# A change to a kernel

A Trainium2 kernel in raw Bass. Each change is traced through the code before it is run; then its result is given, and at the end why.

## The inputs

From the reference program:

~~~python
D_MODEL = 1024
BATCH = 1
SEQ = 1024
DEPTH = 1
DEC_BATCH = 8
DEC_SEQ = 4
PAST_LEN = 1024
PAGE_SIZE = 128
HEAD_DIM = 64
CONV_CH = D_MODEL // 4
CONV_WIDTH = 31
RWKV_HEADS = (3 * D_MODEL // 8) // HEAD_DIM
RWKV_DIM = RWKV_HEADS * HEAD_DIM
ATT_HEADS = (D_MODEL - CONV_CH - RWKV_DIM) // HEAD_DIM
ATT_DIM = ATT_HEADS * HEAD_DIM
MIX_DIM = CONV_CH + RWKV_DIM + ATT_DIM
DECAY_LORA = 64
AAA_LORA = 64
GATE_LORA = 128
CONV_COLS = 2 * CONV_CH
RWKV_COLS = 3 * RWKV_DIM + DECAY_LORA + AAA_LORA + GATE_LORA
ATT_COLS = 3 * ATT_DIM
IN_COLS = CONV_COLS + RWKV_COLS + ATT_COLS
ATT_BLOCK = 128
ATT_BIAS_INIT = -8.0
PEER_HEADS = 8
PEER_DK = 256
N_KEYS = 128
N_EXPERTS = N_KEYS * N_KEYS
PEER_TOPK = 16
PEER_BLOCK = 128
RMS_EPS = 1e-5
LN_EPS = 1e-5
GN_EPS = 64e-5
kernel_name = 'hymba_conv_rwkv7_stickbreak_peer_step'
~~~

The reference program's inputs, by name, type and shape:

~~~text
x_prompt: float32 [1, 1024, 1024]
x_sample: float32 [8, 4, 1024]
cache_k: float32 [1, 80, 128, 6, 64]
cache_v: float32 [1, 80, 128, 6, 64]
state_conv: float32 [1, 8, 30, 256]
state_shift: float32 [1, 8, 1408]
state_wkv: float32 [1, 8, 6, 64, 64]
page_table: int32 [8, 8]
norm1_g: float32 [1, 1024]
w_in: float32 [1, 1024, 3072]
conv_w: float32 [1, 31, 256]
conv_b: float32 [1, 256]
conv_ln_g: float32 [1, 256]
conv_ln_b: float32 [1, 256]
rwkv_mu: float32 [1, 1408]
rwkv_w0: float32 [1, 384]
rwkv_w_up: float32 [1, 64, 384]
rwkv_a0: float32 [1, 384]
rwkv_a_up: float32 [1, 64, 384]
rwkv_g_up: float32 [1, 128, 384]
rwkv_k_k: float32 [1, 384]
rwkv_k_a: float32 [1, 384]
rwkv_r_k: float32 [1, 6, 64]
rwkv_ln_g: float32 [1, 384]
rwkv_ln_b: float32 [1, 384]
att_bias: float32 [1, 6]
w_out: float32 [1, 1024, 1024]
norm2_g: float32 [1, 1024]
peer_w_query: float32 [1, 1024, 2048]
peer_sub_keys: float32 [1, 8, 2, 128, 128]
peer_u: float32 [1, 16384, 1024]
peer_v: float32 [1, 16384, 1024]
final_g: float32 [1024]
~~~

## The kernel

This version passes the check below. Parts that the changes do not touch are left out, as marked.

~~~python
import itertools
import math
from contextlib import ExitStack
import numpy as np
import concourse.bass as bass
from concourse import mybir
F32 = mybir.dt.float32
U32 = mybir.dt.uint32
ALU = mybir.AluOpType
ACT = mybir.ActivationFunctionType
AX = mybir.AxisListType
P = 128
D = 1024
DC = D // P
# ... lines 15 to 18 left out
NBLK = -(-T // P)
# ... lines 20 to 44 left out
PH = 8
TOPK = 16
# ... lines 47 to 53 left out
        self.sem, self.names, self.next = sem, list(names), 0
# ... lines 55 to 58 left out
    def at(self, name, turn=0):
        return turn * len(self.names) + self.names.index(name) + 1
class Chain:
    def __init__(self, eng, sem, base=0):
        self.eng, self.sem, self.base, self.n = eng, sem, base, 0
# ... lines 64 to 84 left out
        ins = nc.tensor.matmul(banks[n % len(banks)][:, c * P:(c + 1) * P], sb.wq[p % SLOTS][:, hc % 2, (4 * j + c) * P:(4 * j + c + 1) * P],
                               sb.keys[:, hc, :], start=True, stop=True)
# ... lines 87 to 96 left out
def project(nc, io, sb):
    with ExitStack() as ctx:
        h = sb.mix[:, :, 0:T]
        sq_x = sb.prc[:, 0:DC, 0:T]
        t_ = lambda name, shape: ctx.enter_context(nc.sbuf_tensor(name, shape, F32))
# ... lines 102 to 110 left out
        lw, aa, cs, before, sq, pw = (temps[:, n, :] for n in range(6))
# ... lines 112 to 119 left out
        sem = lambda name: ctx.enter_context(nc.semaphore(name))
# ... lines 121 to 388 left out
                    V.did(nc.vector.tensor_tensor(before, cs, lw, ALU.subtract), "before")
# ... lines 390 to 550 left out
        sem = lambda name: ctx.enter_context(nc.semaphore(name))
# ... lines 552 to 671 left out
            def at(st, name):
                pe.wait_ge(st.sem, st.at(name))
                pe.sem_inc(sb.passed, 1)
# ... lines 675 to 746 left out
        sem = lambda name: ctx.enter_context(nc.semaphore(name))
# ... lines 748 to 802 left out
                key_kept(nc, None, dve, sb, bk, n)
        @block.scalar
        def _(act):
            def gate(i):
                act.wait_ge(E.sem, E.at(f"gate{i}"))
                for n, (lo, size) in enumerate(pieces):
                    last = nc.scalar.activation(g[:, i, lo:lo + size], b2[n][:, 0:size], ACT.Copy)
                A.did(last, f"gate{i}")
            nc.scalar.activation(sb.prc[:, GA, 1:PW], sb.prc[:, GA, 1:PW], ACT.Sigmoid).then_inc(sig, 1)
            act.wait_ge(V.sem, V.at("centre"))
            A.did(nc.scalar.activation(sq[:, :, :], y, ACT.Square), "sq")
            gate(0)
            act.wait_ge(E.sem, E.at("var"))
            A.did(nc.scalar.activation(sq[:, :, :], b3[:, :, :], ACT.Sqrt, bias=sb.eps[:, 2:3]), "root")
            for n in beside(0):
                key_kept(nc, act, None, sb, bk, n)
            for i in range(1, PR):
                gate(i)
            for n in range(6, WK_EARLY):
                key_kept(nc, act, None, sb, bk, n)
        @block.tensor
        def _(pe):
            def gate(i):
                if i:
                    pe.wait_ge(A.sem, A.at(f"gate{i - 1}"))
                for n, (lo, size) in enumerate(pieces):
                    last = nc.tensor.matmul(b2[n][:, 0:size], g_up[:, i * P:(i + 1) * P], sb.prc[:, GA, 1 + lo:1 + lo + size],
                                            start=True, stop=True)
                E.did(last, f"gate{i}")
            pe.wait_ge(mset, 1)
            E.did(nc.tensor.matmul(b1[:, :, :], m[:, :], y, start=True, stop=True), "mean")
            pe.wait_ge(const_in, 16)
            pe.wait_ge(sig, 1)
            gate(0)
            pe.wait_ge(A.sem, A.at("sq"))
            E.did(nc.tensor.matmul(b3[:, :, :], m[:, :], sq[:, :, :], start=True, stop=True), "var")
            for n in beside(0):
                key_product(nc, pe, sb, bk, n)
            for i in range(1, PR):
                gate(i)
            for n in range(6, WK_EARLY):
                key_product(nc, pe, sb, bk, n)
def peer(nc, io, sb):
    GP, DIAGS = 2, 6
    PAGES = 6
    HN = 2 * KEYS
    LOW = -3.0e38
    LEAD = 2
    GR = P // NS
    TURNS = (NBLK - 1) * PH + PH // GR
    HT = P // 2
    NK = NPG + 1
    HQ = AH * DS
    last = lambda b: b == NBLK - 1
    rows_of = lambda b: NS if last(b) else P
    GROUPS = TOPK // GP
    at_pick = lambda t, k: t * TOPK + k
    at_group = lambda t, q: t * GROUPS + q
    after = lambda t: at_pick(t + 1, 0)
    last_turn = lambda b: min(PH * b + PH, TURNS) - 1
    rows = [slice(r * HT, (r + 1) * HT) for r in range(2)]
    SUMS = lambda b: 2 if last(b) else 4
    Z, LOGIT, SOFT, REST, DIFF, OUT, KEEP = 0, 9, 10, 10, 12, 12, 21
    K_PAGES, V_PAGES = (-4, -3, -2, -1, 0, 1, 5, 6), (7, 8, 9, 10, 11, 12, 17, 18)
    CLOSE, X, SPREAD, H2, TURN, H2T = 24, 33, 34, 35, 35, 38
    EARLY, LATE, BEATS = 5, 38, 64
    STREAMED, W_OUT = tuple(range(3)), DC - 3 + 1
    CLOSED_IN = (0, 5, 6, 1, 7, 3, 2, 4)
    S_SCAN, S_TURN = 9, DB - 2
    ATTENDED = NBLK - 1
    items_of = lambda b: AH * (b + 1)
    units_of = lambda b: -(-items_of(b) // 4)
    unit_at = lambda b, u: sum(units_of(n) for n in range(b)) + u
    length_of = lambda b: 2 * units_of(b) + 7
    tile_of = lambda b, i: b - i // AH
    SPREAD_FINAL, NORMED = {False: (2, 3), True: (0, 1)}, {False: (2, 6), True: (1, GROUPS - 2)}
    early_seq = lambda b: None if b == 0 else DB - 1 if b == DB - 1 else b - 1
    late_seq = lambda b: DB - 2 if b == DB - 2 else None
    late_att = lambda b: b + 2 if b + 2 < ATTENDED else None
    scans = lambda b: ((1, 1, 1, 1), (2, 0, 25, 1), (2, 1, 43, 1)) if b == 0 else \
# ... lines 883 to 889 stand in the diff
    chunk_at = lambda b, c: (b - FRONT) * CPB + c
    def segments(b, u):
        out = []
        for i in range(4 * u, min(4 * u + 4, items_of(b))):
            if out and out[-1][0] == tile_of(b, i):
                out[-1][3] += 1
            else:
                out.append([tile_of(b, i), i - 4 * u, i % AH, 1])
        return out
    occupants = {n: [] for n in range(PAGES)}
    def occupy(slot, what):
        occupants[slot].append(what)
    k_slot, v_slot = (lambda kt: kt % 3), (lambda kt: 3 + kt % 3)
    page_slot = lambda kind, g: (0, 1, 2, 5, 4, 3)[(NPG * (kind == "sv") + g) % PAGES]
    def occupy_attention(b):
        for kt in reversed(range(b + 1)):
            occupy(k_slot(kt), ("k", b, kt))
            occupy(v_slot(kt), ("v", b, kt))
    def occupy_sequence(s):
        for kind in ("sk", "sv"):
            for g in range(NPG):
                occupy(page_slot(kind, g), (kind, s, g))
    occupy_attention(0)
    occupy_attention(1)
    for p in range(DB):
        if early_seq(p) is not None:
            occupy_sequence(early_seq(p))
        if late_att(p) is not None:
            occupy_attention(late_att(p))
        if late_seq(p) is not None:
            occupy_sequence(late_seq(p))
    GROWN = list(itertools.accumulate(sum(kt > 0 for kt, *_ in segments(b, u)) for b in range(ATTENDED) for u in range(units_of(b))))
    slot_of = {what: slot for slot, all_ in occupants.items() for what in all_}
    turn_of = {what: n for all_ in occupants.values() for n, what in enumerate(all_)}
    with ExitStack() as ctx:
        t_ = lambda name, shape, dt=F32: ctx.enter_context(nc.sbuf_tensor(name, shape, dt))
        sem = lambda name: ctx.enter_context(nc.semaphore(name))
        wk = sb.wk
        rows_at_first = sb.ring[:, 1 + SLOTS:, :].rearrange("p r (c d) -> p (r c) d", d=D)[:, 0:len(STREAMED), :]
        wo_of = lambda b, c: wo[:, c - len(STREAMED) + 1, :] if c not in STREAMED else wo[:, 0, :] if b else rows_at_first[:, c, :]
        u_row = lambda m: sb.ring[:, m % RING, 0:D]
        v_row = lambda m, part, cols: sb.ring[part, m % RING, D + cols.start:D + cols.stop]
        uv_row = lambda m: sb.ring[:, m % RING, :]
        h2, h2t, x1 = t_("p_h2", [P, 2, D]), t_("p_h2t", [P, DC, P]), t_("p_x1", [P, 2, D])
        ident, iota = t_("p_ident", [P, P]), t_("iota", [P, TOPK])
        gain_rows = t_("gain_rows", [P, P])
        gain2, gain3 = gain_rows[0:DC, :], gain_rows[HT:HT + DC, :]
        ident4, ident2 = t_("ident_groups", [P, NS]), t_("ident_halves", [P, HT])
        best, where, wheref = t_("best", [P, 2, TOPK]), t_("where", [P, 2, TOPK], U32), t_("where_f", [P, 2, TOPK])
        cand = t_("cand", [P, TOPK, TOPK])
        top, pos = t_("top", [P, TOPK]), t_("pos", [P, TOPK], U32)
        part, partf = t_("pos_part", [P, 2, TOPK], U32), t_("pos_part_f", [P, 2, TOPK])
        same, pick = t_("same", [P, TOPK, TOPK]), t_("pick", [P, 2, TOPK])
        expert, gate = t_("expert", [P, 4, TOPK], U32), t_("p_gate", [P, 4, TOPK])
        neg, expo, esum = t_("neg_max", [P, 1]), t_("exp_top", [P, TOPK]), t_("exp_sum", [P, 1])
        hid, gel, wgt = t_("hidden", [P, 2, GP]), t_("gelu", [P, 2, GP]), t_("weights", [P, 2, GP])
        diag = t_("diag", [P, DIAGS, HT])
        ssq, rstd = t_("p_ssq", [P, 4]), t_("p_rstd", [P, 1])
        mixb, wo = t_("mix_block", [P, CT, P]), t_("w_out_rows", [P, W_OUT, D])
        cssq, crstd = t_("ssq", [P, 1]), t_("close_rstd", [P, 1])
        page, rows_at = t_("pages_ring", [P, PAGES, ATT]), t_("page_rows", [P, DB * NPG], U32)
        page_of, row = t_("pages", [P, DB * NPG], mybir.dt.int32), t_("row", [P, 1])
        qd, s_att = t_("q_diag", [P, PA, 2, DS]), t_("sample_out", [P, PA, NS])
        s_bias, s_seen, s_cap = t_("s_bias", [P, HQ]), t_("s_seen", [P, DB, HQ]), t_("s_cap", [P, HQ])
        tri, ones = t_("s_tri", [P, P]), t_("s_ones", [P, 1])
        units = t_("att_units", [P, 5 * 512 + (AH + PA) * P])
        cut = lambda lo, size: units[:, lo:lo + size]
        logit, soft = (cut(lo * 512, n * 512).rearrange("p (n q) -> p n q", n=n) for lo, n in ((0, 3), (3, 2)))
        after_, q_block = cut(5 * 512, AH * P).rearrange("p (h q) -> p h q", q=P), cut(5 * 512 + AH * P, PA * P).rearrange("p (i q) -> p i q", q=P)
        att = t_("att_block", [P, PA, P])
        xin, ykept = t_("scan_in", [P, 5 * PR, CH]), t_("scan_y", [P, 2, PR, P])
        na, xd, xl, arb, md = (t_(name, [P, n * PR, CH]) for name, n in (("na", 2), ("xd", 1), ("xl", 1), ("arb", 1), ("md", 1)))
        vk, bt, p4, ra = (t_(name, [P, n * PR, CH]) for name, n in (("vk", 2), ("bt", 1), ("p4", 2), ("ra", 1)))
        smask, of_seq = t_("scan_masks", [P, 5, CH]), t_("of_sequence", [P, DB])
        kr, kh, bh, vs = xin[:, 0:2 * PR, :], xin[:, 2 * PR:3 * PR, :], xin[:, 3 * PR:4 * PR, :], xin[:, 4 * PR:5 * PR, :]
        p2, td, rb, zt, tdt = xin[:, 2 * PR:4 * PR, :], vs, xd[:, :, :], p4[:, 0:PR, :], p4[:, PR:2 * PR, :]
        w_rhs, neg_u = kh, bh
        fin = xin[:, 0:4 * PR, :].rearrange("p (a i h) c -> p a i (h c)", a=2, h=CPB)
        at_state = (3 * NK + NPG) * HQ
        zb, sa, sw, suf = (cut(n * NK * HQ, size * HQ) for n, size in ((0, NK), (1, NK), (2, NK), (3, NPG)))
# ... lines 970 to 988 left out
        score_done, exps_done = sem("score_done"), sem("exps_done")
# ... lines 990 to 999 left out
        C = Steps(sem("choice"), [n + str(side) for side in range(2) for n in ("max_a", "at_a", "left", "max_b", "at_b")]
# ... lines 1001 to 1006 left out
        KA = Steps(sem("close_act"), ["ssq", "root", "t0", "t1"])
# ... lines 1008 to 1179 left out
        def _(pool):
# ... lines 1181 to 1191 left out
            for t in range(TURNS):
                b, h = divmod(t, PH)
                pool.wait_ge(C.sem, C.at("expert", t))
# ... lines 1195 to 1204 left out
        def _(dve):
            def choose(t, piece):
                b, h = divmod(t, PH)
                def step(name, ins):
                    C.did(ins, name)
                    dve.wait_ge(C.sem, C.at(name, t))
# ... lines 1211 to 1213 left out
                if piece == 0:
                    dve.wait_ge(score_done, t + 1)
# ... lines 1216 to 1233 left out
                if piece == 3:
                    step("first", nc.vector.tensor_scalar(part[:, 0, :], pos[:, :], int(math.log2(TOPK)), None, ALU.logical_shift_right))
                    step("second", nc.vector.tensor_scalar(part[:, 1, :], pos[:, :], TOPK - 1, None, ALU.bitwise_and))
                    step("parts_f", nc.vector.tensor_copy(partf[:, :, :], part[:, :, :]))
# ... lines 1238 to 1279 left out
            def close_h2(b):
                dve.wait_ge(KA.sem, KA.at("root", b))
# ... lines 1282 to 1498 left out
            def unit_soft(b, u):
# ... lines 1500 to 1502 left out
                if new:
# ... lines 1504 to 1506 left out
                    part = soft[:, n % 2, 0:new * P].rearrange("p (i q) -> p i q", q=P)
                    ins = nc.vector.tensor_tensor(part, part, seen[:, :].unsqueeze(1).to_broadcast([P, new, P]), ALU.mult)
                ins.then_inc(soft_done, 1)
            def unit_diff(b, u):
# ... lines 1511 to 1513 left out
                if new:
# ... lines 1515 to 1517 left out
                    part = logit[:, n % 3, 0:new * P].rearrange("p (i q) -> p i q", q=P)
                    ins = nc.vector.scalar_tensor_tensor(part, tri[:, :].unsqueeze(1).to_broadcast([P, new, P]), -1.0e30, part, ALU.mult, ALU.min)
# ... lines 1520 to 1568 left out
            for t in range(TURNS):
# ... lines 1570 to 1572 left out
                for q in range(GROUPS):
# ... lines 1574 to 1582 left out
                    if gated(t, q) < TURNS:
                        gates(gated(t, q))
                    later_turn, piece = chosen(t, q)
                    if later_turn < TURNS:
# ... lines 1587 to 1596 left out
        def _(act):
            def exps(t):
                act.wait_ge(C.sem, C.at("top_b", t))
# ... lines 1600 to 1606 left out
            def close_root(b):
                act.wait_ge(KV.sem, KV.at("x1", b))
                KA.did(nc.scalar.activation(h2[:, b % 2, :], x1[:, b % 2, :], ACT.Square, accum_out=cssq[:, 0:1]), "ssq")
                act.wait_ge(KA.sem, KA.at("ssq", b))
                KA.did(nc.scalar.activation(crstd[:, :], cssq[:, 0:1], ACT.Sqrt, bias=sb.eps[:, 0:1], scale=1.0 / D), "root")
            def close_turned(b):
                act.wait_ge(KE.sem, KE.at("turn", b))
                if b:
                    act.wait_ge(score_done, PH * b)
                for n in range(2):
                    KA.did(nc.scalar.activation(h2t[:, 4 * n:4 * n + 4, :], B[n][:, :], ACT.Copy), f"t{n}")
# ... lines 1618 to 1699 left out
                    FA.did(nc.scalar.activation(gn_rs[:, :, 0:n_col], RB[1][:, 0:PR * n_col].rearrange("p (i n) -> p i n", n=n_col),
                                                ACT.Sqrt, bias=sb.eps[:, 2:3]), "root")
            def unit_soft(b, u):
                n, k = unit_at(b, u), min(4, items_of(b) - 4 * u)
                act.wait_ge(logit_done, n + 1)
                if n >= 2:
                    act.wait_ge(later_done, n - 1)
                    act.wait_ge(grown, GROWN[n - 2])
                x = soft[:, n % 2, 0:k * P]
                AA.did(nc.scalar.activation(x, logit[:, n % 3, 0:k * P], ACT.Abs), "abs")
                act.wait_ge(AA.sem, AA.at("abs", n))
                AA.did(nc.scalar.activation(x, x, ACT.Exp, scale=-1.0), "exp")
                act.wait_ge(AA.sem, AA.at("exp", n))
                AA.did(nc.scalar.activation(x, x, ACT.Ln, bias=1.0), "ln")
            def unit_weight(b, u):
                n, k = unit_at(b, u), min(4, items_of(b) - 4 * u)
                act.wait_ge(diff_done, n + 1)
                nc.scalar.activation(logit[:, n % 3, 0:k * P], logit[:, n % 3, 0:k * P], ACT.Exp).then_inc(weight_done, 1)
            def attend(b, n):
                softs, weighs = ((n - first) // 2 in range(units_of(b)) and n % 2 == 0 for first in (2, 6))
                if (softs or weighs) and (b or n == 2):
                    nc.scalar.preload_act_table_set("natural_log_exp_and_others")
                if weighs:
                    unit_weight(b, (n - 6) // 2)
                if softs:
                    unit_soft(b, (n - 2) // 2)
                if n == 2 * units_of(b) + 6:
                    act.wait_ge(value_done, unit_at(b, units_of(b)))
                    if b:
                        act.wait_ge(wo_used, b * DC)
                    nc.scalar.activation(att[:, :, :], B[2][:, 0:PA * P], ACT.Copy).then_inc(out_kept, 1)
            def beside(b, n):
                beats(b, n, attend, sample, scan, scan_sample, finish)
                if n == X:
                    close_root(b + 1)
                if n == H2T:
                    close_turned(b + 1)
            act.wait_ge(eps_set, 2)
            for n in range(length_of(0)):
                for k in AHEAD.get(n, ()):
                    key_kept(nc, act, None, sb, Y, k)
                attend(0, n)
                if n >= BESIDE:
                    scan(1, 0, n - BESIDE)
            scan(1, 0, 9)
            close_root(0)
            scan(1, 0, 10)
            scan(1, 0, 11)
            scan(1, 0, 12)
            close_turned(0)
            act.wait_ge(const_in, 16 * 8)
            scan(1, 0, 13)
            scan(1, 0, 14)
            exps(0)
            scan(1, 0, 15)
            exps(1)
            for t in range(TURNS):
                b, h = divmod(t, PH)
                eye, n = (ident4, NS) if last(b) else (ident2, HT)
                for q in range(GROUPS):
                    g = at_group(t, q)
                    act.wait_ge(dotted, GP * (g + 1))
                    nc.scalar.activation(gel[:, g % 2, :], hid[:, g % 2, :], ACT.Gelu_apprx_tanh).then_inc(gelu_done, 1)
                    act.wait_ge(G.sem, G.at("gate", t))
                    act.wait_ge(gelu_done, g + 1)
                    for k in range(GP):
                        nc.scalar.activation(wgt[:, g % 2, k:k + 1], gel[:, g % 2, k:k + 1], ACT.Copy,
                                             scale=gate[:, t % 4, q * GP + k:q * GP + k + 1]).then_inc(weights_done, 1)
                    for k in range(GP):
                        m = g * GP + k
                        act.wait_ge(weights_done, m + 1)
                        if m >= DIAGS:
                            act.wait_ge(uv_free, m - DIAGS + 1)
                        nc.scalar.activation(diag[:, m % DIAGS, 0:n], eye[:, 0:n], ACT.Copy, scale=wgt[:, g % 2, k:k + 1]).then_inc(diag_done, 1)
                    if exped(t, q) < TURNS:
                        exps(exped(t, q))
                    if b and h == 0 and q == 4:
                        norm(b - 1)
                    if not last(b):
                        beside(b, h * GROUPS + q)
# ... lines 1780 to 1792 stand in the diff
                            ins = nc.tensor.matmul(scores[mine, :], h2t[:, c, mine], wk[:, c, head * HN:(head + 1) * HN],
                                                   start=c == 0, stop=c == DC - 1)
# ... lines 1795 to 1801 stand in the diff
                    if b == 0:
                        for k in range(2):
                            pe.wait_ge(sb.wk_kept[k], PH * 2)
                    if 0 < b < ATTENDED:
                        pe.wait_ge(logit_done, unit_at(b + 1, 0))
                        pe.wait_ge(diff_done, unit_at(b + 1, 0))
                    pe.wait_ge(mix_in, 16 * (b + 1 + (GR - 1) * last(b)))
                    if b >= 2:
                        pe.wait_ge(y_ready, b - 1)
                    if b:
                        pe.wait_ge(KA.sem, KA.at("t1", b - 1))
                if c >= DC - PA:
                    if last(b):
                        pe.wait_ge(copied, GR)
                    else:
                        pe.wait_ge(out_kept, b + 1)
                if CT <= c < CT + PR:
                    if b:
                        pe.wait_ge(FV.sem, FV.at("gated", b - FRONT))
                    else:
                        pe.wait_ge(first_in, 16)
                recurrent = s_mixed if last(b) else ykept[:, b % 2, :, :]
                left = mixb[:, c, :] if c < CT else recurrent[:, c - CT, :] if c < CT + PR else att[:, c - (CT + PR), :]
                if b == 0 and c in (0, len(STREAMED)):
                    pe.wait_ge(wo_in[c != 0], 16)
                if b and c in STREAMED:
                    pe.wait_ge(streamed, 16 * ((b - 1) * len(STREAMED) + c + 1))
                for k in range(2):
                    ins = nc.tensor.matmul(CB(b)[k][:, :], left[:, :], wo_of(b, c)[:, k * 512:(k + 1) * 512], start=n == 0, stop=n == DC - 1)
                ins.then_inc(wo_used, 1)
            def final_gain(b):
                if b + 2 < ATTENDED:
                    pe.wait_ge(logit_done, unit_at(b + 3, 0))
                    pe.wait_ge(diff_done, unit_at(b + 3, 0))
                if b + 1 < NBLK and early_seq(b + 1) is not None:
                    pe.wait_ge(SV.sem, SV.at("diff", early_seq(b + 1)))
                pe.wait_ge(KA.sem, KA.at("t1", min(b + 1, NBLK - 1)))
                pe.wait_ge(gain_in, 16)
                for c in range(DC):
                    ins = nc.tensor.matmul(B[c // 4][:, c % 4 * P:(c % 4 + 1) * P], ident[HT:HT + DC, HT + c:HT + c + 1].to_broadcast([DC, P]), gain3,
                                           start=True, stop=True)
                ins.then_inc(gain_spread, 1)
            def close_gain(b):
                pe.wait_ge(KV.sem, KV.at("x1", b))
                for c in range(DC):
                    ins = nc.tensor.matmul(B[c // 4][:, c % 4 * P:(c % 4 + 1) * P], ident[0:DC, c:c + 1].to_broadcast([DC, P]), gain2,
                                           start=True, stop=True)
                KE.did(ins, "gain")
            def close_turn(b):
                pe.wait_ge(KV.sem, KV.at("h2", b))
                for c in range(DC):
                    ins = nc.tensor.transpose(B[c // 4][:, c % 4 * P:(c % 4 + 1) * P], h2[:, b % 2, c * P:(c + 1) * P], ident[:, :])
                KE.did(ins, "turn")
            def scores_with(b, g):
                wait_in(pe, ("sk", b, g))
                if g == 0:
                    pe.wait_ge(q_set, b + 1)
                    pe.wait_ge(KA.sem, KA.at("t1", min(b + 1, ATTENDED - 1)))
                    pe.wait_ge(logit_done, unit_at(min(b + 3, ATTENDED), 0))
                for j in range(PA):
                    ins = nc.tensor.matmul(B[0][:, g * HQ + j * 2 * DS:g * HQ + (j + 1) * 2 * DS], page[:, slot_of["sk", b, g], j * P:(j + 1) * P], qd[:, j, :, :],
                                           start=True, stop=True)
                ins.then_inc(k_used, 1)
                if g == NPG - 1:
                    for j in range(PA):
                        ins = nc.tensor.matmul(B[0][:, NPG * HQ + j * 2 * DS:NPG * HQ + (j + 1) * 2 * DS], sb.kn[:, j, :], qd[:, j, :, :],
                                               start=True, stop=True)
                    ins.then_inc(z_own, 1)
            def later(b):
                pe.wait_ge(SV.sem, SV.at(f"suf{NPG - 2}", b))
                pe.wait_ge(diff_done, unit_at(min(b + 3, ATTENDED), 0))
                nc.tensor.matmul(B[1][:, 0:NK * HQ], tri[:, :], sw, start=True, stop=False, skip_group_check=True)
                SE.did(nc.tensor.matmul(B[1][:, 0:NPG * HQ], ones[:, 0:1].to_broadcast([P, P]), suf, start=False, stop=True, skip_group_check=True), "later")
            def values_with(b, g):
                if g == 0:
                    pe.wait_ge(SA.sem, SA.at("weight", b))
                    if b:
                        pe.wait_ge(SA.sem, SA.at("out", b - 1))
                    pe.wait_ge(out_kept, min(b + 3, ATTENDED))
                wait_in(pe, ("sv", b, g))
# ... lines 1882 to 2098 left out
                    pe.wait_ge(FA.sem, FA.at("sq", k))
                    FE.did(nc.tensor.matmul(by_row(RB[1]), sb.head_mean[:, :], gn_sq[:, :, 0:n_col], start=True, stop=True), "var")
            def unit_scores(b, u):
                n, k = unit_at(b, u), min(4, items_of(b) - 4 * u)
                if u == 0:
                    pe.wait_ge(q_in, 16 * (b + 1))
                    if b:
                        pe.wait_ge(KA.sem, KA.at("t1", b - 1))
                if n:
                    pe.wait_ge(logit_done, n)
                for e in range(2):
                    if e:
                        pe.wait_ge(z_half, n + 1)
                    for i in range(e, k, 2):
                        kt, h = tile_of(b, 4 * u + i), (4 * u + i) % AH
                        wait_in(pe, ("k", b, kt))
                        ins = nc.tensor.matmul(B[0][:, i * P:(i + 1) * P], page[rows[e], k_slot(kt), h // 2 * P:(h // 2 + 1) * P],
                                               q_block[rows[e], h // 2, :], start=True, stop=True)
                    if e == 0:
                        ins.then_inc(z_half, 1)
                ins.then_inc(z_done, 1)
            def unit_later(b, u):
                n, k = unit_at(b, u), min(4, items_of(b) - 4 * u)
                older = [seg for seg in segments(b, u) if seg[0] < b]
                pe.wait_ge(soft_done, n + 1)
                if n:
                    pe.wait_ge(diff_done, n)
                    pe.wait_ge(grown, GROWN[n - 1])
                ins = nc.tensor.matmul(B[1][:, 0:k * P], tri[:, :], soft[:, n % 2, 0:k * P], start=True, stop=not older, skip_group_check=True)
                for kt, i, h, size in older:
                    ins = nc.tensor.matmul(B[1][:, i * P:(i + size) * P], ones[:, 0:1].to_broadcast([P, P]), after_[:, h:h + size, :], start=False, stop=True,
                                           skip_group_check=True)
                ins.then_inc(later_done, 1)
            def unit_values(b, u):
                n, k = unit_at(b, u), min(4, items_of(b) - 4 * u)
                pe.wait_ge(weight_done, n + 1)
                if u == 0 and b:
                    pe.wait_ge(out_kept, b)
                    if b >= 3:
                        pe.wait_ge(SA.sem, SA.at("out", b - 3))
                for i in range(k):
                    kt, h = tile_of(b, 4 * u + i), (4 * u + i) % AH
                    wait_in(pe, ("v", b, kt))
                    ins = nc.tensor.matmul(B[2][rows[h % 2], h // 2 * P:(h // 2 + 1) * P], page[:, v_slot(kt), h * HD:(h + 1) * HD],
                                           logit[:, n % 3, i * P:(i + 1) * P], start=kt == b and h < 2, stop=kt == 0, skip_group_check=True)
                ins.then_inc(value_done, 1)
            def attend(b, n):
                if n % 2 == 0 and n // 2 in range(units_of(b)):
                    unit_scores(b, n // 2)
                if n % 2 and (n - 3) // 2 in range(units_of(b)):
                    unit_later(b, (n - 3) // 2)
                if n % 2 == 0 and (n - 6) // 2 in range(units_of(b)):
                    unit_values(b, (n - 6) // 2)
            def beside(b, n):
                beats(b, n, attend, sample, scan, scan_sample, finish)
                if n - CLOSE in range(DC):
                    close_y(b + 1, n - CLOSE)
                if n == SPREAD:
                    close_gain(b + 1)
                if n == TURN:
                    close_turn(b + 1)
            for n in range(length_of(0)):
                for k in AHEAD.get(n, ()):
                    key_product(nc, pe, sb, Y, k)
                if n == 0:
                    pe.wait_ge(att_in, 16 * 5)
                attend(0, n)
                if n == BESIDE:
                    pe.wait_ge(close_in, 16 * 3)
                if n >= BESIDE:
                    scan(1, 0, n - BESIDE)
                for c in CLOSED.get(n, ()):
                    close_y(0, c)
            scan(1, 0, 9)
            for c in range(DC - PA, DC):
                close_y(0, c)
            scan(1, 0, 10)
            close_gain(0)
            scan(1, 0, 11)
            close_turn(0)
# ... lines 2179 to 2185 stand in the diff
                if h == 0 and b:
                    pe.wait_ge(summed, 4 * b)
                for q in range(GROUPS):
                    for k in range(GP):
                        m = at_group(t, q) * GP + k
                        begin, end = h == 0 and q == 0 and k == 0, t == last_turn(b) and m + 1 == after(t)
                        pe.wait_ge(diag_done, m + 1)
                        if last(b):
                            for j in range(2):
                                ins = nc.tensor.matmul(Y[j][0:NS, :], diag[:, m % DIAGS, 0:NS],
                                                       v_row(m, slice(0, P), slice(j * 512, (j + 1) * 512)), start=begin, stop=end)
                        else:
                            for r, j in ((0, 0), (1, 0), (0, 1), (1, 1)):
# ... lines 2199 to 2206 stand in the diff
                        beside(b, h * GROUPS + q)
            pe.wait_ge(y_ready, NBLK - 1)
            final_gain(NBLK - 1)
class Resident:
    pass
def build(nc, io):
    with ExitStack() as ctx:
        sb = Resident()
        sb.passed = ctx.enter_context(nc.semaphore("passed"))
        sb.wq_in = [ctx.enter_context(nc.semaphore(f"wq_in{n}")) for n in range(SLOTS)]
        sb.wk_done, sb.wk_kept = ctx.enter_context(nc.semaphore("wk_done")), [ctx.enter_context(nc.semaphore(f"wk_kept{n}")) for n in range(2)]
        sb.eps = ctx.enter_context(nc.sbuf_tensor("eps", [P, 4], F32))
        sb.s_q = ctx.enter_context(nc.sbuf_tensor("s_q", [P, PA, NS], F32))
        sb.kn = ctx.enter_context(nc.sbuf_tensor("k_own", [P, PA, P], F32))
        sb.vn = ctx.enter_context(nc.sbuf_tensor("v_own", [P, ATT], F32))
        sb.ends = ctx.enter_context(nc.sbuf_tensor("ends", [P, NCH + DB, PR], F32))
        sb.rwkv_par = ctx.enter_context(nc.sbuf_tensor("rwkv_par", [P, PR, 7], F32))
        sb.head_mean = ctx.enter_context(nc.sbuf_tensor("head_mean", [P, P], F32))
        sb.state = ctx.enter_context(nc.sbuf_tensor("state", [P, PR, HD], F32))
        with ExitStack() as mixer:
            sb.prc = mixer.enter_context(nc.sbuf_tensor("prc", [P, NT, PW], F32))
            with ExitStack() as rwkv:
                t = lambda name, shape, scope=rwkv: scope.enter_context(nc.sbuf_tensor(name, shape, F32))
                sb.mu, sb.head_sum = t("mu", [P, RT]), t("head_sum", [P, P])
                with ExitStack() as chunks:
                    sb.kq, sb.bh = t("kq", [P, PR, SC], chunks), t("bh", [P, PR, SC], chunks)
                    with ExitStack() as projection:
                        sb.mix = t("mix", [P, DC, T], projection)
                        project(nc, io, sb)
                    sb.ring = ctx.enter_context(nc.sbuf_tensor("uv_ring", [P, RING, 2 * D], F32, side="right"))
                    sb.keys = sb.ring[:, 0, :].rearrange("p (h n) -> p h n", n=KEYS)
                    sb.wq = [sb.ring[:, 1 + n, :].rearrange("p (h d) -> p h d", d=D) for n in range(SLOTS)]
                    scan_rwkv(nc, io, sb)
                sb.wk = ctx.enter_context(nc.sbuf_tensor("wk", [P, DC, PH * 2 * KEYS], F32, side="right"))
                finish_rwkv(nc, io, sb)
        peer(nc, io, sb)
def layout(given):
    dense = np.ascontiguousarray
    f4 = np.float32
    a = lambda name: np.asarray(given[name])
    chans = lambda arr, n: arr.reshape(n, P)
    everywhere = lambda arr: dense(np.broadcast_to(arr, (P,) + arr.shape))
    x = np.concatenate([a("x_prompt").reshape(SEQ, D), a("x_sample").reshape(NS, D)], 0)
    w_in = a("w_in")[0].reshape(DC, P, NT + 3 * PA, P)
    part = np.arange(P)
    out = {
        "xT": dense(x.T.reshape(DC, P, T).transpose(1, 0, 2)),
        "x_rows": np.concatenate([x[:SEQ]] + [x[SEQ:]] * (P // NS)).reshape(NBLK, P, D),
        "w_in": dense(w_in.transpose(2, 1, 0, 3)[W_ORDER]),
        "norm1_g": dense(chans(a("norm1_g")[0], DC).T),
        "norm2_g": dense(chans(a("norm2_g")[0], DC)),
        "final_g": dense(chans(a("final_g"), DC)),
        "w_out": dense(a("w_out")[0].reshape(DC, P, D).transpose(1, 0, 2)),
        "ones": np.ones((P, 1), f4),
        "ident": np.eye(P, dtype=f4), "ident_groups": np.tile(np.eye(NS, dtype=f4), (P // NS, 1)),
    }
    bias = a("att_bias")[0]
    later = part[:, None] >= part[None, :]
    seen = part[:, None] < part[None, :]
    key_seq, key_at = part // DS, part % DS
    seen_new = (key_seq[:, None, None] == np.arange(DB)[None, :, None]) & \
        (key_at[:, None, None] < np.tile(np.arange(DS), AH)[None, None, :])
    out.update({
        "att_bias": everywhere(bias),
        "tri": later.astype(f4), "tri_rest": (~later).astype(f4),
        "att_seen": seen.astype(f4),
        "sample_bias": everywhere(np.tile(np.repeat(bias, DS), NPG + 1)),
        "sample_seen": seen_new.astype(f4),
        "pages": everywhere(a("page_table").reshape(DB * NPG)),
        "row": np.arange(P, dtype=f4)[:, None].copy(),
        "cache_k": dense(a("cache_k")[0].reshape(POOLN, PAGE, PA, P).transpose(0, 3, 2, 1)).reshape(-1, ATT), "cache_v": a("cache_v")[0].reshape(-1, ATT),
    })
    conv = lambda name: chans(a(name)[0], CT)
    out.update({
        "conv_w": dense(a("conv_w")[0].T.reshape(CT, P, KW).transpose(1, 0, 2)),
        "conv_affine": dense(np.stack([conv("conv_b"), conv("conv_ln_g"), conv("conv_ln_b")], -1).transpose(1, 0, 2)),
        "state_conv": dense(a("state_conv")[0].transpose(2, 0, 1).reshape(CT, P, DB, KW - 1)),
    })
    par = [a("rwkv_" + name)[0].reshape(PR, P) for name in ("w0", "a0", "k_k", "k_a", "r_k", "ln_g", "ln_b")]
    keep = np.ones(SC, f4)
# ... lines 2287 to 2300 left out
    out.update({
# ... lines 2302 to 2305 left out
        "head_sum": (part[:, None] // HD == part[None, :] // HD).astype(f4),
# ... lines 2307 to 2355 left out
~~~

## The check

Each version is built for the chip and then run in the instruction-level simulator with its race detector on. The run must end, and the outputs must be finite and agree with the reference within bounds. A version can fail by a data race, a semaphore race, a deadlock, NaN or inf, wrong values, a read of memory that it has not written, or a refusal by the build. The simulator fills memory that was never written with NaN and refuses most reads of bytes that still belong to an earlier tile.

## Change 1, to the kernel above

~~~diff
--- before.py
+++ after.py
@@ -883,7 +883,8 @@
         ((b + 2, 0, 2, 1), (b + 2, 1, 20, 1)) if b + 2 < ATTENDED else ()
     finishes = lambda b: ((1, 18), (2, 59)) if b == 0 else ((b + 2, 36),) if b + 2 < ATTENDED else ((ATTENDED, 0),) if b == S_TURN + 1 else ()
     S_STEPS = 26
-    scored = lambda t, q: t + 3 if q == 4 else TURNS
+    PART = DC // 4
+    scored = lambda t, q: (t + 3, q - 3) if q in range(3, 3 + 4) else (TURNS, 0)
     chosen = lambda t, q: (t + 2, q // 2) if q % 2 else (TURNS, 0)
     exped = lambda t, q: t + 2 if q == 7 else TURNS
     gated = lambda t, q: t + 1 if q == 0 else TURNS
@@ -1780,13 +1781,14 @@
             norm(NBLK - 1)
         @block.tensor
         def _(pe):
-            def score(t):
+            def score(t, part):
                 b, h = divmod(t, PH)
-                if h == 0:
-                    pe.wait_ge(KA.sem, KA.at("t1", b))
-                if t:
-                    pe.wait_ge(C.sem, C.at("left1", t - 1))
-                for c in range(DC):
+                if part == 0:
+                    if h == 0:
+                        pe.wait_ge(KA.sem, KA.at("t1", b))
+                    if t:
+                        pe.wait_ge(C.sem, C.at("left1", t - 1))
+                for c in range(part * PART, (part + 1) * PART):
                     if last(b):
                         for g in range(GR):
                             mine, head = slice(g * NS, (g + 1) * NS), h * GR + g
@@ -1795,7 +1797,8 @@
                     else:
                         ins = nc.tensor.matmul(scores[:, :], h2t[:, c, :], wk[:, c, h * HN:(h + 1) * HN],
                                                start=c == 0, stop=c == DC - 1)
-                ins.then_inc(score_done, 1)
+                if part == 3:
+                    ins.then_inc(score_done, 1)
             def close_y(b, n):
                 c = CLOSED_IN[n] if b else n
                 if n == 0:
@@ -2179,7 +2182,8 @@
             scan(1, 0, 12)
             pe.wait_ge(const_in, 16 * 8)
             for t in range(LEAD + 1):
-                score(t)
+                for part in range(4):
+                    score(t, part)
                 scan(1, 0, 13 + t)
             for t in range(TURNS):
                 b, h = divmod(t, PH)
@@ -2199,8 +2203,9 @@
                                 ins = nc.tensor.matmul(Y[r][rows[j], :], diag[rows[r], m % DIAGS, :],
                                                        v_row(m, rows[r], slice(j * 512, (j + 1) * 512)), start=begin, stop=end)
                         ins.then_inc(uv_free, 1)
-                    if scored(t, q) < TURNS:
-                        score(scored(t, q))
+                    scored_turn, part = scored(t, q)
+                    if scored_turn < TURNS:
+                        score(scored_turn, part)
                     if b and (h, q) == SPREAD_FINAL[last(b)]:
                         final_gain(b - 1)
                     if not last(b):
~~~

### Trace

**Step 1. The hunks.**
- Hunk 1: adds `PART = DC // 4`; `scored` now returns a pair, active at q = 3, 4, 5, 6 rather than only at q = 4.
- Hunk 2: `score(t, part)` waits only in part 0 and runs two of the eight c values. It touches the `scores` PSUM, `h2t`, `wk`, and the semaphores of `KA` and `C`.
- Hunk 3: `score_done` is incremented only when `part == 3`.
- Hunk 4: the lead-in runs four parts per turn.
- Hunk 5: the main loop unpacks `scored_turn, part` and issues one part per beat.

**Step 2. Indices.** D = 1024 and P = 128, so DC = 8 and PART = 2. Parts 0 to 3 cover c = 0–1, 2–3, 4–5 and 6–7. `start=c==0` falls in part 0 and `stop=c==DC-1` in part 3. For q = 3..6, q - 3 is 0..3, so the order is right. At q = 7 or q < 3 the pair is `(TURNS, 0)`, and `if scored_turn < TURNS` skips it. NBLK = 9 gives TURNS = 8·8 + 2 = 66. At t = 62 turn 65 is scored; at t = 63 the pair holds 66 and is skipped. Each turn gets all four parts and one increment, so `score_done` still reaches t + 1 after turn t.

**Step 3. Names.** `part` is also the SBUF tile in `part, partf = t_("pos_part", ...)`. Could the new assignment replace it? The assignments sit inside the tensor engine's `_`, so Python makes that name local there, and `score` has its own parameter. The vector code `part[:, 0, :]` resolves to `peer`'s tile. No printed tensor-engine line reads the tile; `v_row` has a lambda parameter of that name. The tile survives.

**Step 4. The accumulation is now open over four beats.** Between parts the queue holds matmuls with `start=True` to `Y`, `B` and `RB`. The Trainium skill's PSUM page says a first matmul clears the written bits of the whole 2 KiB bank over the quadrants it writes, so a group elsewhere in the `scores` bank would turn part 1's add into an overwrite. Who writes that bank? The printed writers name `Y[r]`, `B[0]`, `B[1]`, `B[2]`, `CB(b)[k]` and `RB[1]`; none writes through `scores`. The allocation of `scores` is left out. `close_y` already keeps a group open in the same way over beats 24–31. In the last block the four g slices are 32 partitions each (NS = 32), one quadrant per slice, so their starts do not clear each other. No printed line puts another group into the bank.

**Step 5. Overwriting scores too early.** Part 0 of turn t+3 now comes at q = 3 rather than 4. It still waits for `C.at("left1", t - 1)` of its own turn number, meaning turn t+2. Parts 1–3 follow part 0 on the same queue, and matmuls start and complete in program order by the skill's TensorE page. The reader waits `score_done, t + 1`, raised by the last matmul of part 3. The write-after-read and read-after-write edges are both kept.

**Step 6. Does the earlier wait block?** At turn 0, q = 3, part 0 of turn 3 waits for left1 of turn 2. `chosen(0, 3)` is (2, 1), so the vector engine runs piece 1 of turn 2 in its own iteration q = 3. The contents of pieces 0 and 1 are partly left out. Steps run side 0 then side 1, and `exps` needs top_b at q = 7, so side 1 belongs by piece 1. The choice stands ahead of the lines left out at the end of that iteration. The tensor engine at q = 3 has already waited for `diag_done`, which needs `dotted` of that group. A middle trip, t = 20, asks for left1 of turn 22, chosen at the same beat. No printed line makes that choice depend on tensor work after the new wait.

**Step 7. Does the later completion block?** `choose(t+2, 0)` comes at q = 1 of turn t; its score ends at q = 6 of turn t - 1, three beats before. The tight reader is `close_turned`: `act.wait_ge(score_done, PH * b)`. In block b, `close_turned(b + 1)` runs at beat H2T = 38 and needs 8(b+1). Turn 8b+7 is scored from h = 4, at beats 35, 36, 37 and 38. Its last part therefore lands in beat 38, where it used to be beat 36.

The tensor engine issues the part before `beside(b, 38)`. The diagonals it needs at that beat come from the scalar engine before its own `beside(b, 38)`. So scalar beat 38 can finish, provided that tensor beats 36 and 37 wait for nothing made by `close_turned`.

**Step 8. Who waits for t1 of that block?** `unit_scores` at u = 0 waits `KA.at("t1", b - 1)`; for attention block b+2 that is t1 of b+1, made at this beat 38. `scores_with(6, 0)` waits for t1 of 7, made in block 6 at beat 38. Starting either at beat 36 or 37 would now deadlock. `LATE` is 38 and Z is 0. The longest attention has 12 units, length 31, and 38 + 31 = 69 = 64 + 5, which meets `EARLY`. `K_PAGES` begins at -4, which would be beat 34; scoring there would already hang on `close_turn` at beat 35, so those offsets fit page loads.

Beat 38 is thus the start, and part 3 precedes `beside` there. A part at q = 7 would not have fitted. The body of `beats` is left out.

**Step 9. h2t lifetime.** `h2t` is rewritten only by `close_turned`, whose `score_done` wait now covers all four parts. The next reader, turn 8(b+1), has part 0 at h = 5, q = 3, beat 43, and waits t1 of b+1, issued at beat 38. For turn 64 it is t = 61 in block 7 with t1 of 8. For the first block `close_turned(0)` needs no score.

**Step 10. Other neighbours.** `close_turn` at beat 35 now falls between parts 0 and 1. It writes `B[0]` and `B[1]`, reads `h2`, and leaves `h2t` alone. `final_gain` at (2, 3) follows part 0 and waits for t1 of the current block, made a block earlier. In the lead-in the four parts run back to back, as one loop of eight did. Operands and slice shapes are unchanged, so legality and space are unaffected.

**Step 11. Weighing.** The riskiest new access is part 3 of turn 8b+7 reading `h2t` in the very beat of its rewrite. `act.wait_ge(score_done, PH * b)` orders it, and the part's position before `beside` keeps that wait satisfiable. Remaining doubt is a hidden sharer of the `scores` bank, which would give wrong values, or an unseen step at beats 36–37 that needs t1. The forecast is a pass.

Verdict before the run: it passes the check (chance of passing: 87 in 100).

### Result

The version passed the check. It also gave the right result on a Trainium2 chip.

## Why change 1 passed

A near version deadlocked:

~~~text
DeadlockException: Deadlock detected!
simulate(): machine quiescent with 10 timeline(s) still parked — deadlock:
  Core 0: PE waits for ACT, ACT waits for PE.
  Core 0: PE is stuck at I-25140 (EventSemaphore, just before kernel.py:2118): close_act (Sem231) is 6 and must be >= 8. ACT I-16893 (Activation, kernel.py:1618) would add 1, but ACT is stuck at it; 29 more instructions would add to it.
  Core 0: ACT is stuck at I-16893 (Activation, kernel.py:1618): score_done (Sem182) is 7 and must be >= 8. PE I-25160 (Matmult, kernel.py:1798) would add 1, but comes 15 instructions after I-25140, where PE is stuck; 58 more instructions would add to it.
[cut]
~~~

From that version to this one:

~~~diff
--- before.py
+++ after.py
@@ -885,5 +885,5 @@
     S_STEPS = 26
     PART = DC // 4
-    scored = lambda t, q: (t + 3, q - 4) if q in range(4, 4 + 4) else (TURNS, 0)
+    scored = lambda t, q: (t + 3, q - 3) if q in range(3, 3 + 4) else (TURNS, 0)
     chosen = lambda t, q: (t + 2, q // 2) if q % 2 else (TURNS, 0)
     exped = lambda t, q: t + 2 if q == 7 else TURNS
~~~

The tightest place is beat 38 of a block. There the scalar engine runs `close_turned(b + 1)`, whose `act.wait_ge(score_done, PH * (b + 1))` (printed as `PH * b` inside the function) must be met before it rewrites `h2t`. In the same beat the tensor engine may start `unit_scores(b + 2, 0)`, which waits for `KA.at("t1", b + 1)`, made by that rewrite. So the last part of turn 8b+7 must stand before `beside` of beat 38.

With `(t + 3, q - 3)` and q in 3 to 6, that turn is scored at t = 8b+4. Its parts take beats 35 to 38, and the loop calls `score` before `beside`.

The near version uses q 4 to 7, so part 3 lands in beat 39. Its message fits block 0. The tensor engine is stuck with `close_act` at 6 of 8, and 8 is `KA.at("t1", 1)`, the wait of `unit_scores(2, 0)`. The scalar engine is stuck with `score_done` at 7 of 8. The increment (I-25160) comes 15 instructions after the stuck I-25140. Moving the parts one beat earlier removes the cycle. The rule comes from the code's queue order, and the message confirms it.

The trace in hindsight. The forecast was right. Steps 7 and 8 decided it: they put the last part at beat 38, before `beside`, and step 8 said "A part at q = 7 would not have fitted", which is what the near version's run shows.

Recounted: 66 turns, beats 35 to 38, 12 units, length 31, and 38 + 31 = 69 = 64 + 5 all hold. One clause is false: step 4 puts matmuls with `start=True` to `Y` between the parts. In the printed loop `begin` needs `q == 0`, while the parts stand at q = 3 to 6, so the `Y` matmuls between them all have `start=False`. The forecast did not rest on that clause.

Steps 4, 6 and 8 rested partly on left-out lines: the allocation of `scores`, parts of `choose`, and the body of `beats`. The pass leaves no fault visible in the simulator from these, and the right result on the chip speaks against a `scores` bank sharer that corrupts values.

To carry over. When a matmul group is spread over later beats, find the beat of its last part and every wait on its completion semaphore. Then check that nothing earlier on the tensor queue waits for what those waiters produce.
